# A change to a kernel

A Trainium2 kernel in raw Bass. Each change is traced through the code before it is run; then its result is given, and at the end why.

## The inputs

From the reference program:

~~~python
D_MODEL = 1024
BATCH = 1
SEQ = 512
DEPTH = 2
DEC_BATCH = 8
DEC_SEQ = 4
PAST_LEN = 2048
PAGE_SIZE = 128
H_A = 4
DK_A = 64
DV_A = 128
GATE_RANK = 16
GATE_TAU = 16.0
CHUNK = 64
H_B = 8
P_B = 64
N_B = 64
G_B = 2
CONV_W = 4
D_B = H_B * P_B
CONV_DIM = D_B + 2 * G_B * N_B
POOL_WINDOWS = (2, 4, 8, 16)
POOL_GROUP = 128
D_C = len(POOL_WINDOWS) * POOL_GROUP
POOL_BUF = max(POOL_WINDOWS) - 1
H_D = 8
HD_D = 64
D_D = H_D * HD_D
MOBA_BLOCK = 256
MOBA_TOPK = 3
MOBA_QBLOCK = 32
ROT_DIM = HD_D // 4
ROPE_THETA = 500000.0
N_GROUPS = 4
EXP_PER_GROUP = 8
TOP_FINE = 2
D_EXPERT = 256
D_AB_OUT = H_A * DV_A + D_B
D_CD_OUT = D_C + D_D
DN_ALPHA = (2 * DEPTH) ** 0.25
DN_BETA = (8 * DEPTH) ** -0.25
LN_EPS = 1e-5
RMS_EPS = 1e-6
kernel_name = 'hybrid_gla_ssd_pool_moba_hmoe_step'
~~~

The reference program's inputs, by name, type and shape:

~~~text
x_prompt: float32 [1, 512, 1024]
x_sample: float32 [8, 4, 1024]
state_gla: float32 [8, 4, 64, 128]
state_ssm: float32 [8, 8, 64, 64]
state_conv: float32 [8, 3, 768]
state_pool: float32 [8, 15, 512]
cache_k: float32 [160, 128, 8, 64]
cache_v: float32 [160, 128, 8, 64]
page_table: int32 [8, 16]
ab_w_in: float32 [1024, 2840]
ab_w_gate2: float32 [16, 256]
ab_b_gate: float32 [256]
ab_gla_norm: float32 [128]
ab_conv_w: float32 [4, 768]
ab_conv_b: float32 [768]
ab_dt_bias: float32 [8]
ab_a_log: float32 [8]
ab_d_skip: float32 [8]
ab_ssm_norm: float32 [512]
ab_w_out: float32 [1024, 1024]
cd_w_in: float32 [1024, 2048]
cd_w_pool: float32 [4, 128, 128]
cd_pool_scale: float32 [512]
cd_w_out: float32 [1024, 1024]
moe_w_coarse: float32 [2, 1024, 4]
moe_b_coarse: float32 [2, 4]
moe_w_fine: float32 [2, 4, 1024, 8]
moe_b_fine: float32 [2, 4, 8]
moe_w_gate_up: float32 [2, 4, 8, 1024, 512]
moe_w_down: float32 [2, 4, 8, 256, 1024]
ln_g: float32 [2, 2, 1024]
ln_b: float32 [2, 2, 1024]
~~~

## The kernel

This version passes the check below. Parts that the changes do not touch are left out, as marked.

~~~python
from contextlib import ExitStack
import numpy as np
import concourse.bass as bass
from concourse import mybir
F32 = mybir.dt.float32
I32 = mybir.dt.int32
ALU = mybir.AluOpType
ACT = mybir.ActivationFunctionType
AX = mybir.AxisListType
D = 1024
KD = D // 128
SEQ, NB, NS = 512, 8, 4
NTOK = SEQ + NB * NS
TILES = [(t, 128) for t in range(4)] + [(4, NB * NS)]
ORDER = TILES[4:] + TILES[:4]
ALPHA = 4 ** 0.25
LN_EPS, RMS_EPS = 1e-5, 1e-6
PAST, PAGE, NPG = 2048, 128, 16
# ... lines 19 to 21 left out
NE, SLOT, DE = 32, 64, 256
NPAIR = (NE + (2 * NTOK - NE) // SLOT + 1) // 2
NTILE = 2 * NPAIR
ROWS = 640
FAR = 8192.0
def constants():
# ... lines 28 to 69 left out
    at, cols, out = 0, {}, []
# ... lines 71 to 76 left out
class Count:
    def __init__(self, eng, sem):
        self.eng, self.sem, self.n = eng, sem, 0
    def add(self, ins):
        ins.then_inc(self.sem, 1)
        self.n += 1
    def wait(self):
        self.eng.wait_ge(self.sem, self.n)
    def step(self, ins):
        self.add(ins)
        self.wait()
class Scope(ExitStack):
    used, kept = [], {}
# ... lines 90 to 92 left out
    def sb(self, name, shape, dt=F32):
        return self.enter_context(self.nc.sbuf_tensor(f"{self.name}_{name}", shape, dt))
    def ps(self, name, cols=512):
        return self.enter_context(self.nc.psum_tensor(f"{self.name}_psum_{name}", [128, cols], F32))
    def sem(self, name):
        if f"{self.name}_{name}" in self.kept:
            return self.kept[f"{self.name}_{name}"]
        sem = self.enter_context(self.nc.semaphore(f"{self.name}_{name}"))
        self.used.append(sem.num)
        return sem
    def block(self):
        return self.enter_context(self.nc.Block())
def tok0(t):
    return 128 * t
def reset_stage(nc):
    nums, Scope.used = sorted(set(Scope.used)), []
    with Scope(nc, "reset") as s:
# ... lines 110 to 117 left out
def idle_products(nc, C, out, n):
    for _ in range(n):
        nc.tensor.matmul(out[:, 0:256], C("ident"), C("ones").unsqueeze(1).to_broadcast([128, 2, 128]), start=True, stop=True)
def sum_in_quarters(nc, out, N, lhsT, rhs):
    w = N // 4
    for k in range(KD):
        for q in range(4):
            last = nc.tensor.matmul(out[32 * q:32 * q + 32, 0:w], lhsT(k), rhs(k)[:, q * w:(q + 1) * w],
                                    start=(k == 0), stop=(k == KD - 1), tile_position=(0, 32 * q))
# ... lines 127 to 132 stand in the diff
    V.scalar_tensor_tensor(out=x, in0=x, scalar=ALPHA, in1=y[t][:P, 0, :], op0=ALU.mult, op1=ALU.add).then_inc(added, 1)
    dve.wait_ge(added, i + 1)
    for h in range(2):
        c.add(V.bn_stats(st[:P, t, h, :], x[:, h * 512:(h + 1) * 512]))
# ... lines 137 to 162 stand in the diff
                             then[1].rearrange("(k p) n -> p k n", p=128)[:, :, 512 + 512 * i:1024 + 512 * i])\
                  .then_inc(then[2][i], 16)
            for i, (t, P) in enumerate(ORDER):
                sp.wait_ge(normed, i + 1)
                sp.dma_start(rows[tok0(t):tok0(t) + P, :], X[:P, t, :]).then_inc(stored, 16)
# ... lines 168 to 199 stand in the diff
                if i < 5:
                    t, P = ORDER[i]
                    act.wait_ge(var_in, i + 1)
                    nc.scalar.activation(rstd[:P, t:t + 1], rstd[:P, t:t + 1], ACT.Sqrt).then_inc(root, 1)
                    act.wait_ge(mean_in, i + 1)
                    nc.scalar.activation(X[:P, t, :], X[:P, t, :], ACT.Identity, bias=nmr[:P, t:t + 1],
                                         scale=rstd[:P, t:t + 1]).then_inc(normed, 1)
                if i >= 1:
# ... lines 208 to 217 stand in the diff
        y = combine_rows(E)
        line = E.wd[1][0:1, 0:2 * D]
        g, b = s.ps("g", 2 * 512), s.ps("b", 2 * 512)
        (paired, line_in, gb_out, added, dv, var_in, root, mean_in, normed, final, stored) = (s.sem(x) for x in (
            "paired", "line_in", "gb_out", "added", "dve_steps", "var_in", "root", "mean_in", "normed", "final", "stored"))
        y_in = [s.sem(f"y_in{i}") for i in range(5)]
        block = s.block()
        @block.sync
# ... lines 226 to 231 stand in the diff
                sp.dma_start(dst, X[:P, t, :]).then_inc(stored, 16)
# ... lines 233 to 241 stand in the diff
            for h in range(4):
                last = nc.tensor.matmul((g, b)[h // 2][:, 512 * (h % 2):512 * (h % 2) + 512], C("ones")[0:1, :],
                                        line[:, 512 * h:512 * h + 512], start=True, stop=True)
            last.then_inc(gb_out, 1)
        @block.vector
        def _(dve):
            c, V = Count(dve, dv), nc.vector
            def scale(i, t, P):
                dve.wait_ge(root, i + 1)
                c.step(V.reciprocal(rstd[:P, t:t + 1], rstd[:P, t:t + 1]))
                V.tensor_scalar(nmr[:P, t:t + 1], mv[:P, t, 0:1], rstd[:P, t:t + 1], -1.0, ALU.mult, ALU.mult)\
                 .then_inc(mean_in, 1)
            def affine(i, t, P):
                dve.wait_ge(normed, i + 1)
                if i == 0:
# ... lines 257 to 274 stand in the diff
class MixerInputs:
    def __init__(self, A, s):
        self.convst = s.sb("convst", [128, 6, NB * 3])
        self.cw = s.sb("cw", [128, 6, 5])
# ... lines 279 to 283 left out
        self.small = [(self.cw[:, :, :], A["conv_taps_T"]),
                      (self.convst[:, :, :], A["conv_state_T"]),
                      (self.wg2[:, :], A["w_gate2_dt"]),
                      (self.bg[:, 0:256], A["ab_b_gate"].partition_broadcast(128)),
                      (self.bg[:, 256:264], A["ab_dt_bias"].partition_broadcast(128)),
                      (self.heads[:, 0:8], A["ab_a_log"].partition_broadcast(128)),
                      (self.heads[:, 8:16], A["ab_d_skip"].partition_broadcast(128))]
        self.late = [(self.norms[:, 0:128], A["ab_gla_norm"].partition_broadcast(128)),
                     (self.norms[:, 128:640], A["ab_ssm_norm"].partition_broadcast(128))]
def mixer_ab(nc, A, C, consts, X, xT, pages, kpages, row, wide, back, ahead):
    HALF = NTOK // 2
    with Scope(nc, "ab") as s:
        w = [x[:, :].rearrange("p (k n) -> p k n", k=KD) for x in wide] + [s.sb("w2", [128, KD, 512])]
        I = MixerInputs(A, s)
# ... lines 298 to 331 left out
        ps = [pa, pb, px, pr0, pr1, pc, p6, p7]
        (summed, by_act, by_dve, dv, ac, gd_in, small_in, const_in, table_in, state_in, norm_in, heads_exp, convolved,
         ends_in, log_in, soft_in, silu_x) = (s.sem(x) for x in (
             "summed", "by_act", "by_dve", "dve_steps", "act_steps", "gates_in", "small_in", "consts_in", "table_in",
             "states_in", "norms_in", "heads_exp", "convolved", "ends_ready", "log_ready", "soft_ready", "silu_x"))
        (based, rowed, crossed, sums_out, exps, later_in, decayed, carried, wexp, weighed, att, masked, upd, states, outs, y_out, o_out,
         o_sq, gated, y_sq, root, final, zmask, old_used, added, new_g, new_s) = (s.sem(x) for x in (
# ... lines 339 to 341 left out
        tok_in = [s.sem(f"tokens_in{h}") for h in range(2)]
        w_in = [s.sem(f"w_in{i}") for i in range(3)]
# ... lines 344 to 356 left out
        def bank(n):
# ... lines 358 to 369 left out
        def _(sp):
# ... lines 371 to 374 left out
            for h in range(2):
                sp.dma_start(xT[:, 4 * h:4 * h + 4, :], A["x_T"][:, 4 * h:4 * h + 4, :]).then_inc(tok_in[h], 16)
            piece(0, 2064, 2448)
            for dst, src in I.small:
                sp.dma_start(dst, src).then_inc(small_in, 16)
# ... lines 380 to 390 left out
            sp.dma_start(row[:, :], A["page_table"].rearrange("b n -> (b n)").unsqueeze(0)).then_inc(late, 16)
            for dst, src in I.late:
                sp.dma_start(dst, src).then_inc(norm_in, 16)
# ... lines 394 to 416 left out
        def _(pe):
# ... lines 418 to 445 left out
            def logits():
                copied(pe, "g1")
                pe.wait_ge(small_in, 16 * 7)
                for t, P in TILES:
                    out = begin(f"L{t}")
                    mm(out[:P, 0:264], gT[:, tok0(t):tok0(t) + P], I.wg2[:, :], start=True, stop=True).then_inc(summed, 1)
# ... lines 452 to 490 left out
                    nc.tensor.transpose(pb[:P, 80 + f * 128:80 + (f + 1) * 128], kT[:, f, tk], C("ident"))
                nc.tensor.transpose(pb[:P, 336:464], BT[:, tk], C("ident"))
# ... lines 493 to 498 left out
                    last = nc.tensor.transpose(px[:P, f * 128:(f + 1) * 128], xbcC[:, f, tk], C("ident"))
                last.then_inc(based, 1)
            def rows(i):
# ... lines 502 to 535 left out
            def outputs(i):
# ... lines 537 to 562 left out
                for c in range(2):
                    o, at, tc = slice(64 * c, 64 * c + 64), (2 * t + c) % 3, slice(64 * c, 64 * c + 64)
# ... lines 565 to 594 left out
            def flip(i):
                t, P, tk = tile(i)
                pe.wait_ge(final, i + 1)
# ... lines 598 to 673 left out
        def _(act):
            go, c = nc.scalar.activation, Count(act, ac)
            def half_of(n, dst, scale=1.0):
                ready(act, n)
                go(dst, bank(n)[:, 0:HALF], ACT.Copy, scale=scale).then_inc(by_act, 1)
# ... lines 679 to 691 left out
            def silu_rows(n, dst, after=None):
# ... lines 693 to 696 left out
                go(dst[:, :], bank(n)[:P, :], ACT.Silu).then_inc(by_act, 1)
# ... lines 698 to 712 left out
            def square_o(i):
# ... lines 714 to 718 left out
                for h in range(4):
                    src = yo[i % 2][:P, h * 128:(h + 1) * 128] if t == 4 else px[:P, h * 128:(h + 1) * 128]
# ... lines 721 to 723 left out
            def square_y(i):
# ... lines 725 to 728 left out
                go(ms[:P, t, :], ms[:P, t, :], ACT.Sqrt, bias=eps[:P, :]).then_inc(root, 1)
            def turned(i):
                t, P, tk = tile(i)
                ready(act, f"f{t}0")
                go(xT[:, 0:4, tk], bank(f"f{t}0")[:, :4 * P].rearrange("p (c n) -> p c n", c=4), ACT.Copy).then_inc(by_act, 1)
# ... lines 734 to 776 left out
        def _(dve):
            c, V = Count(dve, dv), nc.vector
            def rest_of(n, dst, sample, scale=1.0):
# ... lines 780 to 785 left out
                V.tensor_scalar(sample, last, scale, None, ALU.mult).then_inc(by_dve, 1)
# ... lines 787 to 801 left out
            def copy(n, dst):
                ready(dve, n)
                P = dst.shape[0]
                V.tensor_copy(dst[:, :], bank(n)[:P, :]).then_inc(by_dve, 1)
# ... lines 806 to 855 left out
            def advance(i):
                t = SEQNO[i]
                for cc in range(2):
                    ch, pu = 2 * t + cc, (pa, pb)[cc]
                    old, new = ch % 3, (ch + 1) % 3
# ... lines 861 to 903 left out
            def settle(i):
# ... lines 905 to 912 left out
                dve.wait_ge(root, i + 1)
# ... lines 914 to 918 left out
                V.scalar_tensor_tensor(out=y, in0=y, scalar=ms[:P, t, 4:5], in1=I.norms[:P, 128:640],
                                       op0=ALU.mult, op1=ALU.mult).then_inc(final, 1)
            def turned(i):
                t, P, tk = tile(i)
                ready(dve, f"f{t}1")
                V.tensor_copy(xT[:, 4:8, tk], bank(f"f{t}1")[:, :4 * P].rearrange("p (c n) -> p c n", c=4)).then_inc(by_dve, 1)
# ... lines 925 to 928 left out
            for h in range(2):
                ready(dve, f"g{h}")
                V.tensor_copy(gT[:, HALF * h:HALF * h + HALF], bank(f"g{h}")[:, 0:HALF]).then_inc(by_dve, 1)
# ... lines 932 to 936 left out
            for t, P in TILES:
# ... lines 938 to 940 left out
                V.scalar_tensor_tensor(out=logit[:P, t, 0:256], in0=p[:P, 0:256], scalar=-1.0, in1=I.bg[:P, 0:256],
                                       op0=ALU.mult, op1=ALU.subtract).then_inc(by_dve, 1)
# ... lines 943 to 1052 left out
class Experts:
    RING = 3
    def __init__(self, nc, A, M, l, wide):
# ... lines 1056 to 1060 left out
        self.xg = [M.sb(f"xg{i}", [128, D]) for i in range(2)]
# ... lines 1062 to 1064 left out
        self.up_in = [[M.sem(f"up{h}_in{i}") for i in range(self.RING)] for h in range(2)]
        self.down_in = [M.sem(f"down_in{i}") for i in range(self.RING)]
# ... lines 1067 to 1069 left out
    def load_up(self, eng, i, halves=(0, 1)):
        for h in halves:
            part = slice(2048 * h, 2048 * h + 2048)
            for a in range(2):
                row = (self.l * NE + 2 * i + a) * 128
                eng.dma_start(self.wg[2 * (i % self.RING) + a][:, part], self.w_gu[row:row + 128, part])\
                   .then_inc(self.up_in[h][i % self.RING], 16)
    def load_down(self, eng, i):
        for a in range(2):
            row = (self.l * NE + 2 * i + a) * 128
# ... lines 1080 to 1092 left out
    def rows(self, pool, xd, i, landed):
# ... lines 1094 to 1096 left out
def settle_stage(nc, name, C, X, lng, lnb, ln_T, mixT, w_dram, l, w_router, b_router, lg, xT, rows, E, back, done, ahead, old=None):
    with Scope(nc, name) as s:
        gb = E.wd[-1][:, 0:2 * D].rearrange("p (a n) -> p a n", a=2)
        w = E.w_out
        st, mv = s.sb("st", [128, 5, 2, 6]), s.sb("mv", [128, 5, 2])
        rstd, nmr = s.sb("rstd", [128, 5]), s.sb("nmr", [128, 5])
        wr, br = s.sb("wr", [128, KD, 36]), s.sb("br", [128, 36])
        gbT, wrg, wrb = s.sb("gbT", [128, 2, KD]), s.sb("wrg", [128, KD, 36]), s.sb("wrb", [128, 72])
        csum, cbias, shift = s.sb("csum", [128, 36]), s.sb("cbias", [128, 36]), s.sb("shift", [128, 36])
# ... lines 1106 to 1118 left out
        to = s.sb("to", [128, 2, NPAIR])
        gate = s.sb("gate", [128, 2, 5])
        free = xT[:, :, :].rearrange("p k n -> p (k n)")
        ohr = free[:, 0:1280].rearrange("p (a n) -> p a n", a=10)
        ci = free[:, 1280:1280 + 30 * NPAIR].rearrange("p (a b n) -> p a b n", a=10, b=3)
        at = 1280 + 30 * NPAIR
        far = free[:, at:at + 320].rearrange("p (a n) -> p a n", a=10)
        ge = free[:, at + 320:at + 320 + 10 * (NPAIR + 1)].rearrange("p (a n) -> p a n", a=10)
        at += 320 + 10 * (NPAIR + 1)
        big = free[:, at:at + 32 * (NTILE - NE)].rearrange("p (a n) -> p a n", n=32)
        pp = ahead
        pt = [s.ps(f"t{i}") for i in range(2)]
        pm, pr = [s.ps(f"m{i}") for i in range(2)], s.ps("r")
        (gb_in, router_in, summed, added, dv, var_in, root, mean_in, normed, final, T_in, T_out, logits, logit_c,
         assigned, ranked, counted, positioned, placed, tiled, ex_in, ex_out, onehots, destined, shared, toks, told, blank, stored, scaled, prepared, prepared_c) = (s.sem(x) for x in (
             "gb_in", "router_in", "summed", "added", "dve_steps", "var_in", "root", "mean_in", "normed", "final",
             "T_in", "T_out", "logits", "logits_copied", "assigned", "ranked", "counted", "positioned", "placed", "tiled",
             "exp_in", "exp_out", "onehots", "destined", "shared", "toks", "told", "blank", "rows_stored", "router_scaled",
             "router_prepared", "prepared_copied"))
        old_in, old_used = s.sem("old_in"), s.sem("old_used")
        w_in = [s.sem(f"w_in{h}") for h in range(2)]
        x_in = [s.sem(f"x_in{i}") for i in range(5)]
        block = s.block()
        @block.sync
        def _(sp):
            sp.dma_start(wr[:, :, :], w_router[l]).then_inc(router_in, 16)
            sp.dma_start(gbT[:, :, :], ln_T).then_inc(router_in, 16)
            sp.dma_start(br[:, :], b_router[l].partition_broadcast(128)).then_inc(router_in, 16)
            if back:
# ... lines 1148 to 1155 stand in the diff
            for i, (t, P) in enumerate(ORDER):
                if i == 4:
                    sp.wait_ge(summed, 10)
                    E.load_up(sp, E.RING - 1)
                sp.wait_ge(final, i + 1)
                sp.dma_start(rows[tok0(t):tok0(t) + P, :], X[:P, t, :]).then_inc(stored, 16)
# ... lines 1162 to 1164 left out
        def _(pool):
            if old:
                pool.wait_ge(old_used, 1)
            for x in E.xg:
# ... lines 1169 to 1172 left out
            for i in range(2):
                E.rows(pool, rows, i, s.kept[f"e{l}_rows{i}"])
        @block.tensor
        def _(pe):
            def project(i, h, ks):
# ... lines 1178 to 1180 left out
                if ks[0] == 0:
                    pe.wait_ge(w_in[h], 16)
                    if 2 * i + h >= 3:
                        pe.wait_ge(added, 2 * i + h - 2)
# ... lines 1185 to 1192 left out
            def prepare():
                pe.wait_ge(scaled, 1)
                last = nc.tensor.matmul(pm[0][:, 0:72], C("ones"), wrb[:, :], start=True, stop=True)
                last.then_inc(prepared, 1)
            def flip(i, h):
                t, P = ORDER[i]
                pe.wait_ge(added, 2 * i + h + 1)
# ... lines 1200 to 1204 left out
                last.then_inc(T_in, 1)
            def score(i, h):
                t, P = ORDER[i]
                pe.wait_ge(T_out, 2 * i + h + 1)
                if i == 0:
                    pe.wait_ge(prepared_c, 1)
# ... lines 1211 to 1222 left out
                last = nc.tensor.matmul(pr[:, 32 * i:32 * i + 32], C("before"), mine,
                                        start=(i == 0), stop=(i == 4), skip_group_check=True)
# ... lines 1225 to 1261 left out
            pe.wait_ge(added, 8)
# ... lines 1263 to 1268 left out
            nc.tensor.matmul(pm[0][:, 0:32], tilesT[:, 0:1].to_broadcast([32, 128]), C("before")[0:32, 0:32],
                             start=True, stop=True)
            nc.tensor.matmul(pm[0][:, 32:64], tilesT[:, 0:1].to_broadcast([32, 128]), C("tri_p")[0:32, 0:32],
# ... lines 1272 to 1274 left out
            for n in range(10):
                if n in (0, 5):
                    pe.wait_ge(onehots, n // 5 + 1)
                last = nc.tensor.matmul(pm[1][:, 0:NPAIR], ohr[:, n, :], ci[:, n, 2, :], start=(n == 0), stop=(n == 9))
# ... lines 1279 to 1284 left out
        @block.vector
        def _(dve):
            c, V = Count(dve, dv), nc.vector
            lt8 = C("lt8").rearrange("p (n m) -> p n m", n=8)
# ... lines 1289 to 1296 stand in the diff
                c.add(last)
                c.wait()
                if i == 4:
                    V.tensor_copy(pick[0:1, 0:1], E.xg[1][0:1, 0:1]).then_inc(old_used, 1)
            def add(i, h):
                t, P = ORDER[i]
                if h == 0:
                    dve.wait_ge(x_in[t], 16)
                dve.wait_ge(summed, 2 * i + h + 1)
                x = X[:P, t, 512 * h:512 * h + 512]
                sums = [(pp[(2 * i + h) % 3][:P, :], x)]
                if t == 4:
                    sums = [(pp[h][32 * q:32 * q + 32, 0:128], x[:, 128 * q:128 * q + 128]) for q in range(4)]
                for f, part in sums:
                    if old:
                        last = V.tensor_tensor(part, part, f, ALU.add)
                    else:
                        last = V.scalar_tensor_tensor(out=part, in0=part, scalar=ALPHA, in1=f, op0=ALU.mult, op1=ALU.add)
# ... lines 1315 to 1320 stand in the diff
                c.step(V.bn_aggr(mv[:P, t, :], st[:P, t, :, :].rearrange("p a b -> p (a b)")))
                V.tensor_scalar(rstd[:P, t:t + 1], mv[:P, t, 1:2], LN_EPS, None, ALU.add).then_inc(var_in, 1)
                dve.wait_ge(root, i + 1)
                c.step(V.reciprocal(rstd[:P, t:t + 1], rstd[:P, t:t + 1]))
                V.tensor_scalar(nmr[:P, t:t + 1], mv[:P, t, 0:1], rstd[:P, t:t + 1], -1.0, ALU.mult, ALU.mult)\
# ... lines 1326 to 1334 stand in the diff
                    dve.wait_ge(logit_c, i)
                c.step(V.scalar_tensor_tensor(out=shift[:P, :], in0=csum[:P, :], scalar=nmr[:P, t:t + 1], in1=cbias[:P, :],
                                              op0=ALU.mult, op1=ALU.add))
            def affine(i):
                t, P = ORDER[i]
                if i == 0:
                    dve.wait_ge(gb_in, 32)
# ... lines 1342 to 1346 left out
                last.then_inc(final, 1)
            def choose(i):
                t, P = ORDER[i]
                dve.wait_ge(logits, i + 1)
                V.scalar_tensor_tensor(out=lg[:P, t, :], in0=pm[i % 2][:P, 0:36], scalar=rstd[:P, t:t + 1], in1=shift[:P, :],
# ... lines 1352 to 1382 left out
            def position(i):
                t, P = ORDER[i]
# ... lines 1385 to 1394 left out
            c.add(V.tensor_tensor(wrg[:, :, :], wr[:, :, :], gbT[:, 0, :].unsqueeze(2).to_broadcast([128, KD, 36]), ALU.mult))
            c.step(V.tensor_tensor(wr[:, :, :], wr[:, :, :], gbT[:, 1, :].unsqueeze(2).to_broadcast([128, KD, 36]), ALU.mult))
            V.tensor_reduce(wrb[:, 0:36], wrg[:, :, :].rearrange("p k n -> p n k"), AX.X, ALU.add)
            V.tensor_reduce(wrb[:, 36:72], wr[:, :, :].rearrange("p k n -> p n k"), AX.X, ALU.add).then_inc(scaled, 1)
# ... lines 1399 to 1404 stand in the diff
                if old:
                    restore(i)
                affine(i - 1)
# ... lines 1408 to 1420 left out
            c.step(V.tensor_tensor(cmpT[:, :], pm[1][0:32, 0:8], C("m64")[0:32, :], ALU.is_gt))
# ... lines 1422 to 1478 left out
        def _(act):
            for i, (t, P) in enumerate(ORDER):
                for h in range(2):
                    act.wait_ge(T_in, 2 * i + h + 1)
                    nc.scalar.activation(xT[:, 4 * h:4 * h + 4, tok0(t):tok0(t) + P],
                                         pt[h][:, :4 * P].rearrange("p (c n) -> p c n", c=4), ACT.Copy).then_inc(T_out, 1)
                act.wait_ge(var_in, i + 1)
                nc.scalar.activation(rstd[:P, t:t + 1], rstd[:P, t:t + 1], ACT.Sqrt).then_inc(root, 1)
                act.wait_ge(mean_in, i + 1)
# ... lines 1488 to 1493 left out
def expert_stage(nc, name, C, E, xT, xd, yd, y_in):
# ... lines 1495 to 1497 left out
    with Scope(nc, name) as s:
        wg, wd = E.wg, E.wd
        xg = E.xg
        xgT = [xT[:, :, 128 * i:128 * i + 128] for i in range(2)]
        sg, hh, hT = xT[:, 0, 256:256 + DE], xT[:, 1, 256:256 + DE], xT[:, 2:4, 256:384]
        Y = [s.sb(f"Y{i}", [128, D]) for i in range(2)]
# ... lines 1504 to 1506 left out
        py = [s.ps(f"y{i}") for i in range(2)]
        wx = [s.sem(f"extra_weights{i}") for i in range(NR)]
        xl = [s.sem(f"rows{i}") for i in range(2)]
        ys = [s.sem(f"kept{i}") for i in range(2)]
        all_landed = s.sem("all_landed")
        (xt, xta, xtd, gh, gu, sl, hr, ht, htc, dn, ya, ydv) = (s.sem(x) for x in (
# ... lines 1513 to 1517 left out
        def _(pool):
            def rows(i):
                pool.wait_ge(xt, i - 1)
                E.rows(pool, xd, i, xl[i % 2])
            def weights(i):
                pool.wait_ge(gu, i - NR + 1)
                pool.wait_ge(dn, i - NR + 1)
                for a in range(2):
                    at = 2 * (i - main) + a
# ... lines 1527 to 1530 left out
            def scatter(i):
                pool.wait_ge(ya, i + 1)
                pool.wait_ge(ydv, i + 1)
                nc.gpsimd.indirect_dma_start(out=yd, in_=Y[i % 2][:, :], in_offset=None,
                                             out_offset=bass.IndirectOffsetOnAxis(ap=E.dest[:, i:i + 1], axis=0),
                                             bounds_check=2 * ROWS - 1, oob_is_err=False).then_inc(ys[i % 2], 16)
# ... lines 1537 to 1541 left out
            tiles = tiles_of(pool)
# ... lines 1543 to 1552 left out
            with pool.If(tiles > 0):
                scatter(main)
                landed(main + 1)
            with pool.If(tiles > 2):
                for i in (main + 1, main + 2):
                    rows(i)
                    weights(i)
                for i in range(main + 1, NPAIR):
                    if i + 2 < NPAIR:
                        rows(i + 2)
                        weights(i + 2)
                    scatter(i)
                landed(NPAIR)
            pool.sem_inc(all_landed, 1)
        @block.sync
        def _(sp):
# ... lines 1569 to 1579 stand in the diff
                pe.wait_ge(xl[i % 2], 16 * (i // 2 + 1))
                if i >= 1:
                    pe.wait_ge(xta, i)
                    pe.wait_ge(xtd, i)
                xv = xg[i % 2][:, :].rearrange("r (p j) -> r j p", j=KD)
                for j in range(KD):
                    last = nc.tensor.transpose(px[j // 4][:, (j % 4) * 128:(j % 4) * 128 + 128], xv[:, j, :], C("ident"))
# ... lines 1587 to 1609 left out
                    last = nc.tensor.transpose(ph[:, j * 128:(j + 1) * 128], hv[:, j, :], C("ident"))
# ... lines 1611 to 1639 left out
            tiles = tiles_of(pe)
# ... lines 1641 to 1643 left out
        def copy_x(i, half, eng, sem):
# ... lines 1645 to 1647 left out
            dst, src = xgT[i % 2][:, 4 * half:4 * half + 4, :], px[half][:, :].rearrange("p (j n) -> p j n", j=4)
            ins = nc.scalar.activation(dst, src, ACT.Copy) if half == 0 else nc.vector.tensor_copy(dst, src)
            ins.then_inc(sem, 1)
        def copy_y(i, half, eng, sem):
# ... lines 1652 to 1654 left out
            dst, share = Y[i % 2][:, 512 * half:512 * half + 512], E.share[:, i:i + 1]
            ins = nc.scalar.activation(dst, py[half][:, :], ACT.Copy, scale=share) if half == 0 else \
                nc.vector.tensor_scalar(dst, py[half][:, :], share, None, ALU.mult)
            ins.then_inc(sem, 1)
        @block.scalar
        def _(act):
# ... lines 1661 to 1679 left out
            tiles = tiles_of(act)
# ... lines 1681 to 1684 left out
        def _(dve):
# ... lines 1686 to 1698 left out
            tiles = tiles_of(dve)
# ... lines 1700 to 1702 left out
class PageLoads:
# ... lines 1704 to 1709 left out
    def k_plain(self, sp, n):
        G, pq, slot = n // 4, n % 4, n % 2
        for b in range(2):
            for j in range(4):
                at = (4 * G + b) * NPG + 4 * pq + j
# ... lines 1715 to 1718 left out
    def k_gather(self, pool, n):
        G, pq, slot = n // 4, n % 4, n % 2
        for b in range(2, 4):
            for j in range(4):
                at = (4 * G + b) * NPG + 4 * pq + j
# ... lines 1724 to 1727 left out
    def v_gather(self, pool, n):
        G, pq, slot = n // 4, n % 4, n % 2
        for b in range(4):
            at = (4 * G + b) * 4 + pq
# ... lines 1732 to 1734 left out
def mixer_cd(nc, A, C, X, xT, pages, kpages, table, wide):
    mixT = xT
    scale = 64 ** -0.5
    flat = X[:, :, :].rearrange("p t n -> p (t n)")
    S = [flat[:, 2048 * G:2048 * G + 2048] for G in range(2)]
    Q = flat[:, 4096:5120].rearrange("p (b c n) -> p b c n", b=NB, c=4)
    with Scope(nc, "cd") as s:
# ... lines 1742 to 1750 left out
        pscale = s.sb("scale", [128, 4])
# ... lines 1752 to 1764 left out
        P = [s.sb(f"P{i}", [128, 2, 512]) for i in range(2)] + [S[1][:, 0:1024].rearrange("p (h n) -> p h n", h=2)]
# ... lines 1766 to 1768 left out
        bc, bd, be, bh = s.ps("c"), s.ps("d"), s.ps("e"), s.ps("h")
        jb = [ab[:, 0:512], ab[:, 512:1024]]
        bf, bg = fg[:, 0:512], fg[:, 512:1024]
        w_in = [s.sem(f"w_in{i}") for i in range(2)]
        k_in, g_in, v_in = ([s.kept[f"cd_{n}{i}"] for i in range(2)] for n in ("k_in", "g_in", "v_in"))
        small_in, kv_stored, pool_stored = s.sem("small_in"), s.kept["cd_kv_stored"], s.kept["cd_pool_stored"]
        (jobs, evicted, rotated, turned, turned_c, q_built, scored, scored_c, soft_in, exps, own_r, own_T, own_c,
         PT_s, PT_c, v_used, summed, O_w, O_T, O_c, windowed, ended, dv) = (s.sem(x) for x in (
# ... lines 1777 to 1779 left out
        (p_scored, p_max, p_exp, p_normed, p_T, p_Tc, p_out, p_outc) = (s.sem(x) for x in (
# ... lines 1781 to 1841 left out
        def _(pe):
            def bank(j):
# ... lines 1844 to 1880 left out
            def turn(x, t):
# ... lines 1882 to 1888 left out
                last.then_inc(turned, 1)
# ... lines 1890 to 1913 left out
            def turn_probs(G):
# ... lines 1915 to 1923 left out
                        last = nc.tensor.transpose(probs_at(G, q)[:, r * 128:(r + 1) * 128], Pv[:, r, :], C("ident"))
# ... lines 1925 to 1928 left out
                nc.tensor.transpose((bh, bd)[G][0:32, 0:128], own[:, :], C("ident")).then_inc(own_T, 1)
# ... lines 1930 to 2089 left out
        def _(act):
            def load(piece, r):
                act.dma_start(w[r][:, :, :], pieces[:, :, 512 * piece:512 * piece + 512]).then_inc(w_in[r], 16)
            def evict(x, t):
                j = job_of[x, t]
                dst = vt if x == "v" else qk
                act.wait_ge(jobs, j + 1)
                if x == "k" and t != "part":
                    act.wait_ge(turned, turn_of["q", t] + 1)
# ... lines 2099 to 2107 left out
            def copy_turned(x, t):
                i, n = turn_of[x, t], rows_of[t]
                act.wait_ge(turned, i + 1)
# ... lines 2111 to 2125 left out
            def mix(g):
                for half in range(2):
                    j = MJ + 2 * g + half
                    act.wait_ge(jobs, j + 1)
                    nc.scalar.activation(mixT[:, g, 272 * half:272 * half + 272], jb[j % 2][:, 0:272], ACT.Copy,
                                         scale=pscale[:, g:g + 1]).then_inc(evicted, 1)
# ... lines 2132 to 2136 left out
            def copy_probs(G):
                if G == 0:
                    act.wait_ge(kv_stored, 32)
                    act.wait_ge(turned, 10)
# ... lines 2141 to 2232 left out
        def _(dve):
# ... lines 2234 to 2268 left out
            def soften(G):
# ... lines 2270 to 2278 left out
                V.tensor_scalar(nb[:, G:G + 1], nb[:, G:G + 1], -scale, None, ALU.mult).then_inc(soft_in, 1)
# ... lines 2280 to 2323 left out
            def p_maxima(i):
# ... lines 2325 to 2330 left out
                V.tensor_scalar(pnb[:, i, :], pnb[:, i, :], -scale, None, ALU.mult).then_inc(p_max, 1)
# ... lines 2332 to 2408 left out
def build(nc, A, cols, ncols):
    xd = nc.dram_tensor("token_rows", [NTOK, D], F32).ap()
    xs = nc.dram_tensor("kept_rows", [NTOK, D], F32).ap()
    yd = nc.dram_tensor("expert_rows", [2 * ROWS, D], F32).ap()
# ... lines 2413 to 2418 left out
    Scope.used, Scope.kept = [], {n: nc.alloc_semaphore(n) for n in names}
    with Scope(nc, "top") as S:
        X = S.sb("X", [128, 5, D])
        consts = S.sb("consts", [128, ncols])
        xT = S.sb("xT", [128, KD, NTOK])
        lg = S.sb("lg", [128, 5, 36])
        wide = [S.sb(f"wide{i}", [128, KD * 512]) for i in range(2)]
        def C(name):
            return consts[:, cols[name][0]:cols[name][1]]
# ... lines 2428 to 2430 left out
        def rows_at(l, t):
            if l:
                return xs[tok0(t):tok0(t) + TILES[t][1], :]
            return A["x_prompt"][0, tok0(t):tok0(t) + 128, :] if t < 4 else A["x_sample"].rearrange("b s d -> (b s) d")
        for l in range(2):
            J = Scope(nc, f"ahead{l}")
            if l == 1:
                reset_stage(nc)
                mixer_cd(nc, A, C, X, xT, pages, kpages, table, wide)
            ahead = [J.ps(f"{i}") for i in range(3)]
            if l == 0:
                mixer_ab(nc, A, C, consts, X, xT, pages, kpages, table, wide, lambda t: rows_at(0, t), ahead)
            reset_stage(nc)
            with Scope(nc, f"m{l}") as M:
                E = Experts(nc, A, M, l, wide)
                settle_stage(nc, f"n{l}0", C, X, A["ln_g"][l, 0], A["ln_b"][l, 0], A["ln_T"][l], xT, A["cd_w_out" if l else "ab_w_out"],
                             l, A["w_router"], A["b_router"], lg, xT, xd, E,
                             None if l == 0 else lambda t: rows_at(l, t), 0 if l else 3, ahead,
                             (A["ln_g"][0, 1], A["ln_b"][0, 1]) if l else None)
# ... lines 2450 to 2459 stand in the diff
    nc = bacc.Bacc("TRN2", target_bir_lowering=False, num_devices=1)
    table, cols = constants()
    arrays = {n: np.ascontiguousarray(inputs[n]) for n in IN}
    arrays["consts"] = table
    rows = np.concatenate([arrays["x_prompt"].reshape(SEQ, D), arrays["x_sample"].reshape(NB * NS, D)])
    arrays["x_T"] = np.ascontiguousarray(rows.reshape(NTOK, KD, 128).transpose(2, 1, 0))
# ... lines 2466 to 2492 left out
    A = {}
    feed = {}
    for n, a in arrays.items():
        A[n] = nc.dram_tensor("in_" + n, a.shape, mybir.dt.from_np(a.dtype), kind="ExternalInput").ap()
        feed["in_" + n] = a
    for n, shape in OUT + TURNED:
        A[n] = nc.dram_tensor("out_" + n, shape, F32, kind="ExternalOutput").ap()
# ... lines 2500 to 2509 left out
    got = (out["y_p"], out["y_s"], gla_p, ssm_p, conv[0:3].reshape(1, 3, 768), pool_p, out["k_p"], out["v_p"],
           gla_s, ssm_s, conv[3:].reshape(NB, 3, 768), pool_s, out["k_s"], out["v_s"])
    return tuple(np.ascontiguousarray(a) for a in got)
~~~

## The check

Each version is built for the chip and then run in the instruction-level simulator with its race detector on. The run must end, and the outputs must be finite and agree with the reference within bounds. A version can fail by a data race, a semaphore race, a deadlock, NaN or inf, wrong values, a read of memory that it has not written, or a refusal by the build. The simulator fills memory that was never written with NaN and refuses most reads of bytes that still belong to an earlier tile. The race detector takes semaphore waits and drains, with what follows from them, as order. Queue order serves between TensorE's matmuls and transposes, except in the row-tile case below; on another engine it does not order a compute instruction's write after an earlier compute instruction's read, whatever the distance. It also counts as data races, when nothing orders them, two engines on one PSUM bank and 32-partition quadrant, reads included; two matmuls from different row tiles of one tiling mode into one bank and quadrant; and two Pool instructions in which different Q7 cores both read or both write the same 16 partitions, the cores being counted from each operand's start partition. A wait on an engine's compute instruction covers its earlier compute instructions. Most reads of SBUF or PSUM bytes last written under another tensor's name are refused, padding included.

## Change 1, to the kernel above

~~~diff
--- before.py
+++ after.py
@@ -127,6 +127,17 @@
     return last
 def combine_rows(E):
     return [w[:, 0:2 * D].rearrange("p (k n) -> p k n", k=2) for w in E.wg[0:4] + E.wd[0:1]]
+def load_rows(sp, y, y_dram, y_in, tiles):
+    for t, P in tiles:
+        for k in range(2):
+            row = ROWS * k + tok0(t)
+            sp.dma_start(y[t][:P, k, :], y_dram[row:row + P, :]).then_inc(y_in[t], 16)
+def pair_rows(nc, pool, y, y_in, added, paired):
+    for i, (t, P) in enumerate(ORDER):
+        pool.wait_ge(y_in[t], 32)
+        if i >= 1:
+            pool.wait_ge(added, i)
+        nc.gpsimd.tensor_tensor(y[t][:P, 0, :], y[t][:P, 0, :], y[t][:P, 1, :], ALU.add).then_inc(paired, 1)
 def sum_and_spread(nc, V, dve, c, X, y, i, t, P, st, mv, rstd, paired, added, var_in):
     x = X[:P, t, :]
     dve.wait_ge(paired, i + 1)
@@ -137,26 +148,31 @@
     c.wait()
     c.step(V.bn_aggr(mv[:P, t, :], st[:P, t, :, :].rearrange("p a b -> p (a b)")))
     V.tensor_scalar(rstd[:P, t:t + 1], mv[:P, t, 1:2], LN_EPS, None, ALU.add).then_inc(var_in, 1)
-def pass_stage(nc, name, C, X, ln_T, E, then, xT, rows):
+def pass_stage(nc, name, C, X, ln_T, y_dram, E, then, xT, rows):
     with Scope(nc, name) as s:
         st, mv = s.sb("st", [128, 5, 2, 6]), s.sb("mv", [128, 5, 2])
         rstd, nmr = s.sb("rstd", [128, 5]), s.sb("nmr", [128, 5])
         gbT = s.sb("gbT", [128, 2, KD])
         y = combine_rows(E)
-        pt = [s.ps(f"t{i}") for i in range(4)]
+        pt = [s.ps(f"t{i}") for i in range(6)]
         (paired, gb_in, added, dv, var_in, root, mean_in, normed, T_in, T_act, T_dve, stored) = (s.sem(x) for x in (
             "paired", "gb_in", "added", "dve_steps", "var_in", "root", "mean_in", "normed", "T_in", "T_act", "T_dve", "rows_stored"))
         y_in = [s.sem(f"y_in{i}") for i in range(5)]
         block = s.block()
+        def turned(i, k):
+            P, bank = ORDER[i][1], (0, 0, 0, 0, 1, 1, 2, 2)[k]
+            at = k - (0, 4, 6)[bank]
+            return pt[3 * (i % 2) + bank][:, at * P:(at + 1) * P]
         def copy_chunk(eng, i, k):
             t, P = ORDER[i]
-            dst, src = xT[:, k, tok0(t):tok0(t) + P], pt[2 * (i % 2) + k // 4][:, (k % 4) * P:(k % 4 + 1) * P]
+            dst, src = xT[:, k, tok0(t):tok0(t) + P], turned(i, k)
             g, b = gbT[:, 0, k:k + 1], gbT[:, 1, k:k + 1]
             if eng is nc.scalar:
                 return nc.scalar.activation(dst, src, ACT.Identity, bias=b, scale=g)
             return nc.vector.tensor_scalar(dst, src, g, b, ALU.mult, ALU.add)
         @block.sync
         def _(sp):
+            load_rows(sp, y, y_dram, y_in, ORDER[2:])
             sp.dma_start(gbT[:, :, :], ln_T).then_inc(gb_in, 16)
             for i in range(2):
                 sp.dma_start(then[0][i][:, :].rearrange("p (k n) -> p k n", k=KD),
@@ -168,32 +184,35 @@
             sp.wait_ge(stored, 16 * 5)
         @block.gpsimd
         def _(pool):
-            for t, P in ORDER:
-                pool.wait_ge(y_in[t], 32)
-                nc.gpsimd.tensor_tensor(y[t][:P, 0, :], y[t][:P, 0, :], y[t][:P, 1, :], ALU.add).then_inc(paired, 1)
+            pair_rows(nc, pool, y, y_in, added, paired)
         @block.tensor
         def _(pe):
             for i, (t, P) in enumerate(ORDER):
                 pe.wait_ge(normed, i + 1)
                 if i >= 2:
                     pe.wait_ge(T_act, i - 1)
+                    pe.wait_ge(T_dve, i - 1)
                 for k in range(KD):
-                    last = nc.tensor.transpose(pt[2 * (i % 2) + k // 4][:, (k % 4) * P:(k % 4 + 1) * P],
-                                               X[:P, t, k * 128:(k + 1) * 128], C("ident")[:P, :P])
+                    last = nc.tensor.transpose(turned(i, k), X[:P, t, k * 128:(k + 1) * 128], C("ident")[:P, :P])
                 last.then_inc(T_in, 1)
         @block.vector
         def _(dve):
             c, V = Count(dve, dv), nc.vector
-            for i, (t, P) in enumerate(ORDER):
-                sum_and_spread(nc, V, dve, c, X, y, i, t, P, st, mv, rstd, paired, added, var_in)
-                dve.wait_ge(root, i + 1)
-                c.step(V.reciprocal(rstd[:P, t:t + 1], rstd[:P, t:t + 1]))
-                V.tensor_scalar(nmr[:P, t:t + 1], mv[:P, t, 0:1], rstd[:P, t:t + 1], -1.0, ALU.mult, ALU.mult)\
-                 .then_inc(mean_in, 1)
-            dve.wait_ge(gb_in, 16)
-            dve.wait_ge(T_in, 5)
-            for k in range(4, KD):
-                copy_chunk(V, 4, k).then_inc(T_dve, 1)
+            for i in range(6):
+                if i < 5:
+                    t, P = ORDER[i]
+                    sum_and_spread(nc, V, dve, c, X, y, i, t, P, st, mv, rstd, paired, added, var_in)
+                    dve.wait_ge(root, i + 1)
+                    c.step(V.reciprocal(rstd[:P, t:t + 1], rstd[:P, t:t + 1]))
+                    V.tensor_scalar(nmr[:P, t:t + 1], mv[:P, t, 0:1], rstd[:P, t:t + 1], -1.0, ALU.mult, ALU.mult)\
+                     .then_inc(mean_in, 1)
+                if i >= 1:
+                    if i == 1:
+                        dve.wait_ge(gb_in, 16)
+                    dve.wait_ge(T_in, i)
+                    for k in range(6 if i < 5 else 4, KD):
+                        last = copy_chunk(V, i - 1, k)
+                    last.then_inc(T_dve, 1)
         @block.scalar
         def _(act):
             for i in range(6):
@@ -208,10 +227,10 @@
                     if i == 1:
                         act.wait_ge(gb_in, 16)
                     act.wait_ge(T_in, i)
-                    for k in range(KD if i < 5 else 4):
+                    for k in range(6 if i < 5 else 4):
                         last = copy_chunk(nc.scalar, i - 1, k)
                     last.then_inc(T_act, 1)
-def final_stage(nc, name, C, X, lng, lnb, E, out):
+def final_stage(nc, name, C, X, lng, lnb, y_dram, E, out):
     with Scope(nc, name) as s:
         st, mv = s.sb("st", [128, 5, 2, 6]), s.sb("mv", [128, 5, 2])
         rstd, nmr = s.sb("rstd", [128, 5]), s.sb("nmr", [128, 5])
@@ -226,6 +245,7 @@
         def _(sp):
             sp.dma_start(line[:, 0:D], lng.partition_broadcast(1)).then_inc(line_in, 16)
             sp.dma_start(line[:, D:2 * D], lnb.partition_broadcast(1)).then_inc(line_in, 16)
+            load_rows(sp, y, y_dram, y_in, ORDER[2:])
             for i, (t, P) in enumerate(ORDER):
                 sp.wait_ge(final, i + 1)
                 dst = out[0][0, tok0(t):tok0(t) + P, :] if t < 4 else out[1].rearrange("b s d -> (b s) d")
@@ -233,9 +253,7 @@
             sp.wait_ge(stored, 16 * 5)
         @block.gpsimd
         def _(pool):
-            for t, P in ORDER:
-                pool.wait_ge(y_in[t], 32)
-                nc.gpsimd.tensor_tensor(y[t][:P, 0, :], y[t][:P, 0, :], y[t][:P, 1, :], ALU.add).then_inc(paired, 1)
+            pair_rows(nc, pool, y, y_in, added, paired)
         @block.tensor
         def _(pe):
             pe.wait_ge(line_in, 32)
@@ -257,18 +275,27 @@
                     dve.wait_ge(gb_out, 1)
                 c.step(V.tensor_tensor(X[:P, t, :], X[:P, t, :], g[:P, :], ALU.mult))
                 V.tensor_tensor(X[:P, t, :], X[:P, t, :], b[:P, :], ALU.add).then_inc(final, 1)
-            for i in range(6):
-                if i < 5:
-                    sum_and_spread(nc, V, dve, c, X, y, i, *ORDER[i], st, mv, rstd, paired, added, var_in)
+            def last_tile(i, t, P):
+                x = X[:P, t, :]
+                c.step(V.scalar_tensor_tensor(out=x, in0=x, scalar=mv[:P, t, 0:1], in1=g[:P, :], op0=ALU.subtract, op1=ALU.mult))
+                dve.wait_ge(root, i + 1)
+                c.step(V.reciprocal(rstd[:P, t:t + 1], rstd[:P, t:t + 1]))
+                V.scalar_tensor_tensor(out=x, in0=x, scalar=rstd[:P, t:t + 1], in1=b[:P, :], op0=ALU.mult, op1=ALU.add)\
+                 .then_inc(final, 1)
+            for i, (t, P) in enumerate(ORDER):
+                sum_and_spread(nc, V, dve, c, X, y, i, t, P, st, mv, rstd, paired, added, var_in)
+                if i < 4:
+                    scale(i, t, P)
                 if i >= 1:
                     affine(i - 1, *ORDER[i - 1])
-                if i < 5:
-                    scale(i, *ORDER[i])
+            last_tile(4, *ORDER[4])
         @block.scalar
         def _(act):
             for i, (t, P) in enumerate(ORDER):
                 act.wait_ge(var_in, i + 1)
                 nc.scalar.activation(rstd[:P, t:t + 1], rstd[:P, t:t + 1], ACT.Sqrt).then_inc(root, 1)
+                if i == 4:
+                    break
                 act.wait_ge(mean_in, i + 1)
                 nc.scalar.activation(X[:P, t, :], X[:P, t, :], ACT.Identity, bias=nmr[:P, t:t + 1],
                                      scale=rstd[:P, t:t + 1]).then_inc(normed, 1)
@@ -1148,8 +1175,9 @@
                 for i, (t, P) in enumerate(ORDER):
                     sp.dma_start(X[:P, t, :], back(t)).then_inc(x_in[t], 16)
                     if i == 0:
-                        for a in range(2):
-                            sp.dma_start(E.xg[a][:, :], old[a].partition_broadcast(128)).then_inc(old_in, 16)
+                        for p in (slice(0, 32), slice(32, 128)):
+                            for a in range(2):
+                                sp.dma_start(E.xg[a][p, :], old[a].partition_broadcast(p.stop - p.start)).then_inc(old_in, 16)
             sp.dma_start(gb[:, 0, :], lng.partition_broadcast(128)).then_inc(gb_in, 16)
             sp.dma_start(gb[:, 1, :], lnb.partition_broadcast(128)).then_inc(gb_in, 16)
             E.fill(sp, range(E.RING - 1))
@@ -1289,8 +1317,8 @@
             def restore(i):
                 t, P = ORDER[i]
                 dve.wait_ge(x_in[t], 16)
-                if i == 0:
-                    dve.wait_ge(old_in, 32)
+                if i <= 1:
+                    dve.wait_ge(old_in, 32 if i == 0 else 64)
                 x = X[:P, t, :]
                 c.step(V.scalar_tensor_tensor(out=x, in0=x, scalar=ALPHA, in1=E.xg[0][:P, :], op0=ALU.mult, op1=ALU.mult))
                 last = V.scalar_tensor_tensor(out=x, in0=E.xg[1][:P, :], scalar=ALPHA, in1=x, op0=ALU.mult, op1=ALU.add)
@@ -1315,6 +1343,10 @@
                 last.then_inc(added, 1)
                 dve.wait_ge(added, 2 * i + h + 1)
                 c.add(V.bn_stats(st[:P, t, h, :], x))
+            def prepare_out():
+                dve.wait_ge(prepared, 1)
+                c.add(V.tensor_copy(csum[:, :], pm[0][:, 0:36]))
+                V.tensor_tensor(cbias[:, :], pm[0][:, 36:72], br[:, :], ALU.add).then_inc(prepared_c, 1)
             def spread(i):
                 t, P = ORDER[i]
                 c.wait()
@@ -1326,9 +1358,8 @@
                  .then_inc(mean_in, 1)
                 dve.wait_ge(mean_in, i + 1)
                 if i == 0:
-                    dve.wait_ge(prepared, 1)
-                    c.add(V.tensor_copy(csum[:, :], pm[0][:, 0:36]))
-                    V.tensor_tensor(cbias[:, :], pm[0][:, 36:72], br[:, :], ALU.add).then_inc(prepared_c, 1)
+                    if not old:
+                        prepare_out()
                     c.wait()
                     dve.wait_ge(prepared_c, 1)
                 else:
@@ -1399,6 +1430,8 @@
             if old:
                 restore(0)
             add(0, 0)
+            if old:
+                prepare_out()
             add(0, 1)
             spread(0)
             for i in range(1, 5):
@@ -1569,11 +1602,7 @@
             for i in range(NR, main):
                 E.load(sp, i, gh, gu, dn)
             sp.wait_ge(all_landed, 1)
-            y = combine_rows(E)
-            for t, P in ORDER:
-                for k in range(2):
-                    row = ROWS * k + tok0(t)
-                    sp.dma_start(y[t][:P, k, :], yd[row:row + P, :]).then_inc(y_in[t], 16)
+            load_rows(sp, combine_rows(E), yd, y_in, ORDER[:2])
         @block.tensor
         def _(pe):
             def x_T(i):
@@ -2450,10 +2479,10 @@
                 J.close()
                 expert_stage(nc, f"e{l}", C, E, xT, xd, yd, [Scope.kept[f"n{l}1_y_in{i}"] for i in range(5)])
                 if l == 0:
-                    pass_stage(nc, "n01", C, X, A["ln2_T"], E, (wide, A["cd_w_in"], [Scope.kept[f"cd_w_in{i}"] for i in range(2)]),
+                    pass_stage(nc, "n01", C, X, A["ln2_T"], yd, E, (wide, A["cd_w_in"], [Scope.kept[f"cd_w_in{i}"] for i in range(2)]),
                                xT, xs)
                 else:
-                    final_stage(nc, "n11", C, X, A["ln_g"][l, 1], A["ln_b"][l, 1], E, (A["y_p"], A["y_s"]))
+                    final_stage(nc, "n11", C, X, A["ln_g"][l, 1], A["ln_b"][l, 1], yd, E, (A["y_p"], A["y_s"]))
 def kernel(**inputs):
     import concourse.bacc as bacc
     import concourse.bass_utils as bass_utils
~~~

### Trace

1. The hunks, in order.
 - `load_rows` and `pair_rows` are new. They touch `y[t]`, `y_in[t]`, `added` and `paired`.
 - `pass_stage` gains `y_dram`. PSUM `pt` goes from 4 to 6 banks, `turned` maps chunk to bank, sp loads `ORDER[2:]`, PE also waits on `T_dve`, DVE copies chunks 6 and 7 (4 to 7 for the last tile), and ACT copies 0 to 5 (0 to 3 for the last).
 - `final_stage` has sp load `ORDER[2:]`, uses `pair_rows`, moves `scale` before `affine`, adds `last_tile`, and ACT breaks at i == 4.
 - `settle_stage` sync issues four DMAs into `E.xg` instead of two, all on `old_in`.
 - `restore` waits 32 at i = 0 and 64 at i = 1.
 - `prepare_out` is split out of `spread` and, with `old`, called between `add(0, 0)` and `add(0, 1)`.
 - `expert_stage` loads only `ORDER[:2]`, and the callers pass `yd`.

2. Row loads. `ORDER` is tiles 4, 0, 1, 2, 3. The expert stage loads tiles 4 and 0, into `wd[0]` and `wg[0]`; the next stage loads 1, 2, 3 into `wg[1..3]`. Each `y_in[t]` still receives exactly two DMAs, total 32, and the only wait is for 32. Could the later loads read `yd` before the scatters land? sp passed `sp.wait_ge(all_landed, 1)` before, and the later loads follow on that engine. `s.sem("y_in0")` in scope `n01` or `n11` returns the kept semaphore, the same object the expert stage increments. The wide-buffer loads ran unwaited beside the use of `y` before this change, so they are disjoint from it. Closed.

3. `pair_rows`. At i = 0 Pool waits `y_in[4]` 32 and gives `paired` 1. DVE adds and gives `added` 1. At i = 1 Pool waits `added` 1, at i = 4 `added` 4. DVE trip i needs `paired` i+1, which needs only DVE trip i-1. There is no cycle. Every operand starts at partition 0, so each Q7 core keeps its own partitions.

4. Banks in `pass_stage`. For P = 128, chunks 0-3 fill bank 0, columns 0 to 511; chunks 4, 5 give `at` 0, 1 in bank 1; chunks 6, 7 give 0, 1 in bank 2. Tile i uses `pt[3*(i%2)+bank]`. For trips 0 to 3 ACT reads banks 0 and 1 and DVE reads bank 2. For the last tile ACT reads 0-3 in bank 0, and DVE reads 4-7 in banks 1 and 2. No bank has two readers. PE at i = 2 waits `T_act` 1 and `T_dve` 1; at i = 4 both 3. Each semaphore rises once per tile, since `last.then_inc` stands outside the k loop. Six banks of eight fit, because `J.close()` released `ahead` and the final stage's banks belong to another scope.

5. Progress in `pass_stage`. DVE trip 1 finishes its scaling, then waits `T_in` 1, which needs `normed` 1 from ACT trip 0, which needs `mean_in` 1 from DVE trip 0. At trip 5 it waits `T_in` 5, needing `normed` 5 and `T_dve` 3, all reached earlier. `gb_in` is waited at i == 1 before the first DVE copy. In-order completion of DVE work makes `last` cover chunk 6 too. Closed.

6. `last_tile`. After `sum_and_spread(4)`, `affine(3)` waits `normed` 4, which ACT supplied at its fourth trip. The ACT break skips only the wait on a `mean_in` that is no longer given. `(x - mean) * g`, waited by `c.step`, then `root` 5, the reciprocal, then `x * rstd + b`: this is the layer norm. Each instruction has one tensor from SBUF and one from PSUM, within the one-PSUM-input limit. `g` is complete since `gb_out` was waited at `affine(0)`. `final` reaches 5, and sp waits 5 for the fifth store. Moving `scale(i)` ahead needs `root` i+1, which ACT gives without needing `affine`. Closed.

7. `prepare_out`. It waits `prepared` 1, given by PE after `scaled` 1. DVE gives `scaled` before `restore(0)`. Where PE calls `prepare()` is left out. If it stood after a wait for `added` 2, this would cycle; nothing printed shows that. `csum` and `cbias` are read only after `c.wait()` and `wait_ge(prepared_c, 1)`. PE's later use of `pm[0]` waits `prepared_c` in `score`. Open only in the unseen call order.

8. `old_in`. The issue order is `xg[0][0:32]`, `xg[1][0:32]`, `xg[0][32:128]`, `xg[1][32:128]`, and all four carry `.then_inc(old_in, 16)`. The loop has no sp wait between them, so all four can be in flight. The total is 64. DVE runs `dve.wait_ge(old_in, 32 if i == 0 else 64)`. Does 32 mean that the first two have landed?

9. The Trainium skill's DMA page, under why a DMA increments its semaphore by 16, states that a DMA's engines finish independently and that when two DMAs in flight share a semaphore, a wait for the first can be filled by the second's early completions. The same page says that completion is not FIFO per issuing engine. Here, with 64 increments outstanding, 32 may come wholly from the 32:128 pieces, or from a mixture. For HWDGE the sequencer can even write the 16 - k part at once when fewer engines are used.

10. Could sp's queue order rescue it? No: that page says two DMAs through one engine are not ordered in their writes. Could another wait order it? `x_in[4]` counts only the X load, issued before these four. `restore(0)` has P = 32 and reads `E.xg[0][:32, :]` directly after the wait; `scaled`, `summed` and the rest say nothing of `xg`. Nothing else covers it. The former code waited 32 out of a total of 32, which had no such ambiguity. At i = 1 the wait of 64 is the full total and is sound.

11. Neighbours. The DMAs reach disjoint partitions 0-31 and 32-127, with source broadcasts of 32 and 96 rows, so shapes match. `old_used` is still incremented after tile i == 4's restore, and Pool waits it before touching `E.xg`, so no later overlap arises. The `back` branch with `old` runs only for l = 1.

12. Weighing. The pass, final and expert hunks close on their counts. The one structural fault is the intermediate wait `old_in >= 32` while four increments of 16 to one semaphore are unordered. Different increments can meet that wait, and this holds on every schedule as a matter of order, whatever values arrive. The unordered read of `xg` is its consequence, so a data-race report is the second possibility; a deadlock through the unseen `prepare()` position is remote. The forecast is a semaphore race at `restore(0)` in the second layer's settle stage.

Verdict before the run: it fails with a semaphore race (chance of passing: 9 in 100).

### Result

The version failed with a semaphore race.

~~~text
SemaphoreRace: DVE (I-8509) waits for semaphore $207 n10_old_in >= 32, which can be met by SP (I-8098) (incremented it to 16), SP (I-8099) (incremented it to 32) and also by SP (I-8100) (incremented it to 48), SP (I-8101) (incremented it to 64): on hardware the wait may pass after either.
~~~

## Trying a fix

Steps 8 to 10 found this: I-8509 is the wait for 32 in `restore(0)`; I-8098 and I-8099 load rows 0 to 31, I-8100 and I-8101 rows 32 to 127. Each pair needs its own semaphore, awaited at its full 32.

~~~diff
--- before.py
+++ after.py
@@ -1163,5 +1163,5 @@
              "exp_in", "exp_out", "onehots", "destined", "shared", "toks", "told", "blank", "rows_stored", "router_scaled",
              "router_prepared", "prepared_copied"))
-        old_in, old_used = s.sem("old_in"), s.sem("old_used")
+        old_in, old_rest, old_used = s.sem("old_in"), s.sem("old_rest"), s.sem("old_used")
         w_in = [s.sem(f"w_in{h}") for h in range(2)]
         x_in = [s.sem(f"x_in{i}") for i in range(5)]
@@ -1176,7 +1176,7 @@
                     sp.dma_start(X[:P, t, :], back(t)).then_inc(x_in[t], 16)
                     if i == 0:
-                        for p in (slice(0, 32), slice(32, 128)):
+                        for p, landed in ((slice(0, 32), old_in), (slice(32, 128), old_rest)):
                             for a in range(2):
-                                sp.dma_start(E.xg[a][p, :], old[a].partition_broadcast(p.stop - p.start)).then_inc(old_in, 16)
+                                sp.dma_start(E.xg[a][p, :], old[a].partition_broadcast(p.stop - p.start)).then_inc(landed, 16)
             sp.dma_start(gb[:, 0, :], lng.partition_broadcast(128)).then_inc(gb_in, 16)
             sp.dma_start(gb[:, 1, :], lnb.partition_broadcast(128)).then_inc(gb_in, 16)
@@ -1319,5 +1319,5 @@
                 dve.wait_ge(x_in[t], 16)
                 if i <= 1:
-                    dve.wait_ge(old_in, 32 if i == 0 else 64)
+                    dve.wait_ge(old_in if i == 0 else old_rest, 32)
                 x = X[:P, t, :]
                 c.step(V.scalar_tensor_tensor(out=x, in0=x, scalar=ALPHA, in1=E.xg[0][:P, :], op0=ALU.mult, op1=ALU.mult))
~~~

Each semaphore now receives two increments of 16 and is awaited only at 32, so no other DMA can meet either wait. Tile 4 reads only rows 0 to 31; DVE has passed both waits before tile 0 reads all 128 rows. One more semaphore is taken per settle stage, probably within the limit. The remaining risk is a second fault behind the first, such as the unseen place of `prepare()`. Chance of passing: 88 in 100.

The patched version passed the check.

The run confirms that the patch cures the fault: each pair of loads has a semaphore awaited at its full count, though the patched version was not run on a chip. It keeps the early start on rows 0 to 31 and the other hunks, and costs one more semaphore, which the build accepted. The place of `prepare()`, left out of the listing, caused no deadlock in this run. A wait for 64 in `restore(0)` would also remove the race, but tile 4 would then wait for all four loads; the second semaphore keeps the early start.

## Why change 1 failed

The deciding rule is in the Trainium skill's DMA page: the engines of a DMA finish independently, and when two DMAs in flight share a semaphore, a wait for the earlier one can be filled by the later one's early completions. Before the change, the wait asked for everything that its semaphore could receive. A chip is exposed too: the page reports stale partitions read on trn2 from such sharing.

The trace in hindsight. The forecast was right, and steps 8 to 10 decided it.

Step 3 is false in "which needs only DVE trip i-1": Pool also waits for the two row loads at `pool.wait_ge(y_in[t], 32)`. Those loads wait for nothing in that loop, so there is still no cycle.

Step 4's "No bank has two readers" holds within a tile but is false across tiles: the second bank of the even set is read by ACT for trips 0 and 2 and by DVE for the last tile. The reads are not concurrent, since PE waits for `T_act` 3 before it refills the bank and DVE waits for `T_in` 5, so the finding stands.

Step 6 is false in "Each instruction has one tensor from SBUF and one from PSUM": the `V.reciprocal` in `last_tile` has only an SBUF input, `rstd`. The two `scalar_tensor_tensor` calls do fit.

Step 6 is also false in "The ACT break skips only the wait on a `mean_in` that is no longer given": the break also skips the Identity activation of the last tile and its `.then_inc(normed, 1)`. That does no harm, because `last_tile` does the normalising itself and `affine` waits for `normed` only up to 4.

Step 7 left the position of PE's `prepare()` open because those lines are left out. The patched version keeps the early `prepare_out()` and passed, which settles that doubt for the simulator, as it does the closings of steps 2 to 6. Step 2 rested partly on the older code having run.

To carry over. Where several DMAs share a semaphore, as when a load is split into pieces so that a consumer can start early, check each wait: every increment that it does not count must be ordered after the wait, or after the increments that it counts. With uncounted DMAs in flight on the semaphore and no such order, an intermediate multiple of 16 does not tell which piece has landed.
